# A change to a kernel

A Trainium2 kernel in raw Bass. Each change is traced through the code before it is run; then its result is given, and at the end why.

## The inputs

From the reference program:

~~~python
D_MODEL = 1024
BATCH = 1
SEQ = 1024
DEPTH = 1
CHUNK = 64
N_META = 16
SSD_PAD = (-N_META) % CHUNK
D_MIX = 2 * D_MODEL
D_A = D_MIX // 4
D_B = D_MIX // 2
D_C = D_MIX // 4
CONV_A_K = 3
SSM_HEAD_DIM = 64
SSM_HEADS = D_B // SSM_HEAD_DIM
SSM_GROUPS = 2
SSM_HPG = SSM_HEADS // SSM_GROUPS
SSM_STATE = 128
SSM_CONV_K = 4
CONF_K = 31
NORM_EPS = 1e-6
LN_EPS = 1e-5
IN_SIZES = [D_A, D_A, D_A, D_A,
            D_B, D_B, SSM_GROUPS * SSM_STATE, SSM_GROUPS * SSM_STATE, SSM_HEADS,
            D_C, D_C, D_C]
N_IN = int(sum(IN_SIZES))
IN_SPLITS = [int(v) for v in np.cumsum(IN_SIZES)[:-1]]
kernel_name = "hybrid_conv_ssd_conformer_trunk"
_drawn_inputs = setup_inputs
def setup_inputs(seed: int = 0) -> dict:
    key = jax.random.key(seed)
    ks = jax.random.split(key, 20)
    f32 = jnp.float32
    x = jax.random.normal(ks[0], (BATCH, SEQ, D_MODEL), f32)
    meta = jax.random.normal(ks[1], (N_META, D_MODEL), f32)
    pre_g = 1.0 + 0.05 * jax.random.normal(ks[2], (DEPTH, D_MODEL), f32)
    post_g = 1.0 + 0.05 * jax.random.normal(ks[3], (DEPTH, D_MODEL), f32)
    w_in = jax.random.normal(ks[4], (DEPTH, D_MODEL, N_IN), f32) * D_MODEL ** -0.5
    w_out = jax.random.normal(ks[5], (DEPTH, D_MIX, D_MODEL), f32) * D_MIX ** -0.5
    conv_a_w = jax.random.normal(ks[6], (DEPTH, CONV_A_K, D_A), f32) * CONV_A_K ** -0.5
    n_xbc = D_B + 2 * SSM_GROUPS * SSM_STATE
    ssm_conv_w = jax.random.normal(ks[7], (DEPTH, SSM_CONV_K, n_xbc), f32) * SSM_CONV_K ** -0.5
    ssm_conv_b = 0.02 * jax.random.normal(ks[8], (DEPTH, n_xbc), f32)
    dt0 = jnp.exp(jax.random.uniform(ks[9], (DEPTH, SSM_HEADS), f32, math.log(1e-3), math.log(1e-1)))
    dt_bias = dt0 + jnp.log(-jnp.expm1(-dt0))
    a_log = jnp.log(jax.random.uniform(ks[10], (DEPTH, SSM_HEADS), f32, 1.0, 16.0))
    d_skip = 1.0 + 0.1 * jax.random.normal(ks[11], (DEPTH, SSM_HEADS), f32)
    ssm_norm_g = 1.0 + 0.05 * jax.random.normal(ks[12], (DEPTH, D_B), f32)
    conf_conv_w = jax.random.normal(ks[13], (DEPTH, CONF_K, D_C), f32) * CONF_K ** -0.5
    conf_conv_b = 0.02 * jax.random.normal(ks[14], (DEPTH, D_C), f32)
    conf_ln_g = 1.0 + 0.05 * jax.random.normal(ks[15], (DEPTH, D_C), f32)
    conf_ln_b = 0.02 * jax.random.normal(ks[16], (DEPTH, D_C), f32)
    return {"x": x, "meta": meta, "pre_g": pre_g, "post_g": post_g, "w_in": w_in, "w_out": w_out,
            "conv_a_w": conv_a_w, "ssm_conv_w": ssm_conv_w, "ssm_conv_b": ssm_conv_b,
            "dt_bias": dt_bias, "a_log": a_log, "d_skip": d_skip, "ssm_norm_g": ssm_norm_g,
            "conf_conv_w": conf_conv_w, "conf_conv_b": conf_conv_b,
            "conf_ln_g": conf_ln_g, "conf_ln_b": conf_ln_b}
def setup_inputs(seed=0):
    import zlib
    import numpy as np
    out = dict(_drawn_inputs(seed))
    spreads = {}
    factors = {'ssm_conv_b': 3.322,
     'conf_conv_b': 8.0,
     'conf_ln_g': 5.828,
     'conf_ln_b': 27.045,
     'ssm_norm_g': 3.367}
    for name, (base, spread) in spreads.items():
        noise = np.random.default_rng([zlib.crc32(name.encode()), seed]).standard_normal(out[name].shape)
        drawn = base * np.exp(spread * noise) if base else spread * noise
        out[name] = __import__('jax').numpy.asarray(drawn.astype(out[name].dtype))
    for name, factor in factors.items():
        out[name] = (out[name] * factor).astype(out[name].dtype)
    return out
~~~

## The kernel

This version passes the check below. Parts that the changes do not touch are left out, as marked.

~~~python
from contextlib import ExitStack
import concourse.bass as bass
from concourse import mybir
ALU = mybir.AluOpType
ACT = mybir.ActivationFunctionType
F32 = mybir.dt.float32
F32R = mybir.dt.float32r
P = 128
D = 1024
META = 16
SEQ = 1024
L = META + SEQ
# ... lines 13 to 16 left out
N_A, N_B, N_C = D_A // P, D_B // P, D_C // P
N_Y = N_A + N_B + N_C
HEADS, HD = 16, 64
GROUPS = 2
HPG = HEADS // GROUPS
GT = N_B // GROUPS
KA, KS, KC = 3, 4, 31
# ... lines 24 to 29 stand in the diff
    def __init__(self, before, rounds, slots, chunks, banks=None):
        self.rounds, self.slots, self.chunks = rounds, slots, chunks
        self.tile0 = before.tile0 + before.rounds * len(before.slots) if before else 0
        self.chunk0 = before.chunk0 + before.rounds * before.per_round if before else 0
        self.loads0 = [before.loads0[s] + before.rounds * before.slots.count(s) if before else 0 for s in range(3)]
        self.per_round = sum(map(len, chunks))
        self.banks = banks or [q % 3 for q in range(self.per_round)]
    def tile(self, i, p):
        return self.tile0 + i * len(self.slots) + p
    def chunk(self, i, q):
        return self.chunk0 + i * self.per_round + q
    def first(self, p):
        return sum(map(len, self.chunks[:p]))
    def loads(self, i, p):
        s = self.slots[p]
        return self.loads0[s] + i * self.slots.count(s) + self.slots[:p + 1].count(s)
# ... lines 46 to 52 stand in the diff
BY_TOKEN = (6, 7)
N_TILES = PH_OUT.tile(2, 0)
N_CHUNKS = PH_OUT.chunk0
OUT_K = [4, 5, 6, 7, 8, 9, 10, 11, 0, 1, 2, 3, 12, 13, 14, 15]
PRM = {}
for _name, _n in [("pre_g", KD), ("ssm_w", 12 * (KS + 1)), ("conf_w", 4 * (KC + 1)),
                  ("ln_g", 4), ("ln_b", 4), ("gain", N_Y), ("d_skip", N_B), ("a_log", HEADS),
                  ("conv_a", 4 * KA), ("dt_bias", 1), ("norm_eps", 1), ("ln_eps", 1)]:
    PRM[_name] = (sum(n for _, n in PRM.values()), _n)
N_PRM = sum(n for _, n in PRM.values())
def hybrid_mixer_kernel(nc, xT, x, w_tiles, params, post_g, acum_dram, out):
# ... lines 64 to 71 left out
    PAD_C = KC - 1 - META
# ... lines 73 to 105 left out
    prm, cur_ssm, cur_conf, cur_a = (small[n] for n in ("prm", "cur_ssm", "cur_conf", "cur_a"))
    dts, cur_dt, a_neg, dt_dec, r_b, ssq, ssq0, r_out, r_in, r_c, credits = (
        small[n] for n in ("dts", "cur_dt", "a_neg", "dt_dec", "r_b", "ssq", "ssq0", "r_out", "r_in", "r_c", "credits"))
    W = o
# ... lines 110 to 112 left out
    dt_cm = at("dt_cm", W + 9088, [HEADS, L])
    acum_rows = at("acum_rows", W + 8368, [HEADS, SEQ])
    NDT = (TOK + 1) * HEADS
    sp = [at(f"sp{n}", W + 10144 + NDT * n, [P, NDT]) for n in range(6)]
# ... lines 117 to 129 left out
    PAD_A = KA - 1
    t1 = at("t1", W + 6272, [P, PAD_A + SEQ + 8])
    t2 = at("t2", W + 7320, [P, L])
    ytmp = at("ytmp", W + 9392, [P, GT, P])
# ... lines 134 to 144 left out
    ps = ctx.enter_context(nc.psum_tensor("ps", [P, 8, HALF], F32))
    bB, bX, bS, bY, bO = 3, 4, 5, 6, 7
    def prm_col(name, j=0, n=1):
        return prm[:, PRM[name][0] + j:PRM[name][0] + j + n]
    def sem(name):
        return ctx.enter_context(nc.semaphore(name))
    prm_in, w_in = sem("prm_in"), [sem(f"w_in{s}") for s in range(3)]
    xch_in = [sem(f"xch_in{n}") for n in range(3)]
    consts = sem("consts")
    sq_done, sq_summed, stat_done, sd_done, diag_done, rbc_done, hn_done, hhi_done, h_ready = map(
        sem, ("sq_done", "sq_summed", "stat_done", "sd_done", "diag_done", "rbc_done", "hn_done", "hhi_done", "h_ready"))
    whi_done, wlo_done = sem("whi_done"), sem("wlo_done")
    in_done, in_evac = sem("in_done"), sem("in_evac")
    dve_step = sem("dve_step")
    dtT_done, dt_abs, dt_act, sp_abs, dt_den, dt_ready = map(
        sem, ("dtT_done", "dt_abs", "dt_act", "sp_abs", "dt_den", "dt_ready"))
    cum_done, cum_copied, diff_done, dec_done, cumT_done, rows_ready, rows_saved = map(
        sem, ("cum_done", "cum_copied", "diff_done", "dec_done", "cumT_done", "rows_ready", "rows_saved"))
    meta_ready = sem("meta_ready")
# ... lines 164 to 171 stand in the diff
              "cnorm_done", "csilu_done", "yc_done"))
    zb_done, sqs_done, bms_done, bsd_done, rb_done = map(sem, ("zb_done", "sqs_done", "bms_done", "bsd_done", "rb_done"))
    yhi_done, ylo_done, out_done, pass_done, part_done, sum_done = map(
        sem, ("yhi_done", "ylo_done", "out_done", "pass_done", "part_done", "sum_done"))
    ssq_done, ssq0_done, osd_done, x_tm_in, pg_in, scaled_done, fin_done, saved = (
        sem("ssq_done"), sem("ssq0_done"), sem("osd_done"), [sem("x_tm_in0"), sem("x_tm_in1")], sem("pg_in"),
        sem("scaled_done"), sem("fin_done"), [sem("saved0"), sem("saved1")])
    def y_f32(k, a=0, n=SEQ):
        if k < N_A:
            return y_a[:, k, a:a + n]
        if k < N_A + N_B:
            return xbc[:, k - N_A, META + a:META + a + n]
        return y_c[:, k - N_A - N_B, a:a + n]
    def y_rest(k, a=0, n=SEQ):
        if k < N_A:
            return lo_a[:, k, a:a + n]
        if k < N_A + N_B:
            return lo_b[:, k - N_A, META + a:META + a + n]
# ... lines 190 to 192 left out
    def banks(b, n):
# ... lines 194 to 196 left out
    def _(eng):
# ... lines 198 to 200 left out
        for n, (a, w) in enumerate(FULL):
            eng.dma_start(x_in[:, :, a:a + w], xT[:, :, a:a + w]).then_inc(xch_in[n], 16)
            if n == 0:
                eng.dma_start(prm[:], params).then_inc(prm_in, 16)
            load_w(PH_FIRST.slots[n], n)
        def next_w(ph, i, p):
            eng.wait_ge(in_done, ph.chunk(i, ph.first(p)))
            last = p + 1 == len(ph.slots)
            load_w(0 if last else ph.slots[p + 1], ph.tile(i, p + 1))
        eng.wait_ge(in_done, 7)
        load_w(0, PH_XC.tile0)
        with eng.Fori(0, PH_XC.rounds) as i:
            for p in range(5):
                next_w(PH_XC, i, p)
        for p in range(3):
            next_w(PH_X3, 0, p)
# ... lines 217 to 223 stand in the diff
                src = acum_dram[HPG * g:HPG * (g + 1), bass.ds(m * P, P)]
                eng.dma_start(e[g][:], src.partition_broadcast(P)).then_inc(e_in[g], 16)
        def load_rows_by_channel(m):
            eng.wait_ge(ssm_silu, CREDIT + 12)
            eng.wait_ge(y_done, CREDIT + m * GROUPS)
            for h in range(2):
                src = acum_dram[h:HEADS:2, bass.ds(m * P, P)]
                eng.dma_start(ea[HD * h:HD * (h + 1)], src.partition_broadcast(HD)).then_inc(ea_in, 16)
        with eng.Fori(0, PH_AS.rounds) as j:
            load_rows(j * 2)
            next_w(PH_AS, j, 0)
            load_rows_by_channel(j * 2)
            next_w(PH_AS, j, 1)
            load_rows(j * 2 + 1)
            next_w(PH_AS, j, 2)
            load_rows_by_channel(j * 2 + 1)
            next_w(PH_AS, j, 3)
# ... lines 241 to 253 left out
        for n in range(1, 16):
# ... lines 255 to 257 left out
            else:
                eng.wait_ge(in_done, N_CHUNKS - (2 if n == 1 else 0))
# ... lines 260 to 275 left out
    def _(eng):
# ... lines 277 to 282 left out
        eng.memset(sp[0][:], -1e4).then_inc(consts, 1)
        eng.wait_ge(consts, 7)
        eng.affine_select(out=ident[:], in_=ident[:], compare_op=ALU.not_equal, fill=1.0, base=0,
                          pattern=[[-1, P]], channel_multiplier=1).then_inc(consts, 1)
        eng.affine_select(out=tri[:], in_=tri[:], compare_op=ALU.is_ge, fill=0.0, base=0,
                          pattern=[[1, P]], channel_multiplier=-1).then_inc(consts, 1)
        eng.affine_select(out=mask4[:, 2:4, :], in_=mask4[:, 2:4, :], compare_op=ALU.is_ge, fill=0.0, base=0,
                          pattern=[[0, 2], [1, P]], channel_multiplier=-1).then_inc(consts, 1)
    @block.scalar
    def _(eng):
        act = eng.activation
        def split_w(slot, loads, n=1):
            eng.wait_ge(w_in[slot], loads * 16)
            act(w_hi[:, slot, :], w_raw[:, slot, :], ACT.Copy).then_inc(whi_done, 1)
# ... lines 297 to 301 left out
        def evac(ph, i, q, dst, func=ACT.Copy, rows=P, bias=0.0):
            p = next(p for p in range(len(ph.slots) - 1, -1, -1) if q >= ph.first(p))
            a, w = ph.chunks[p][q - ph.first(p)]
            eng.wait_ge(in_done, ph.chunk(i, q) + 1)
            act(dst, ps[0:rows, ph.banks[q], 0:w], func, bias=bias).then_inc(in_evac, 1)
        eng.wait_ge(prm_in, 16)
        act(credits[:, 8:9], prm_col("norm_eps"), ACT.Sqrt).then_inc(ssm_silu, 1)
        def squares(n):
            a, w = FULL[n]
            eng.wait_ge(xch_in[n], 16)
            act(sq_in[:, :, a:a + w], x_in[:, :, a:a + w], ACT.Square).then_inc(sq_done, 1)
        def rms(n):
            eng.wait_ge(stat_done, n + 1)
            act(r_in[:, 3 * n:3 * n + 3], ps[:, bO, 3 * n:3 * n + 3], ACT.Sqrt, bias=prm_col("norm_eps")).then_inc(sd_done, 1)
        def head_in(n):
            a, w = FULL[n]
            eng.wait_ge(hn_done, n + 1)
            act(h_hi[:, :, a:a + w], x_in[:, :, a:a + w], ACT.Copy).then_inc(hhi_done, 1)
# ... lines 320 to 329 stand in the diff
        squares(0)
        split_w(0, 1)
        rms(0)
        squares(1)
        head_in(0)
        rms(1)
        split_w(1, 1)
        squares(2)
        split_w(2, 1)
        head_in(1)
        rms(2)
        first_out(0)
# ... lines 342 to 352 stand in the diff
            for q, (a, w) in enumerate(FULL):
                evac(ph, i, 3 * n + q, xr[n][:, KS - 1 + a:KS - 1 + a + w])
                if q == 0 and between:
                    between()
        def ssm_act(r, n):
            eng.wait_ge(ssm_conv, CREDIT + 3 * r + n + 1)
            act(xbc[:, bass.ds(3 * r + n, 1), :].rearrange("p o l -> p (o l)"), acc[n][:], ACT.Silu).then_inc(ssm_silu, 1)
        with eng.Fori(0, PH_XC.rounds) as i:
            ph = PH_XC
# ... lines 362 to 367 left out
            for q, (a, w) in enumerate(FULL):
                evac(ph, i, 9 + q, sg[:, a:a + w], ACT.Sigmoid)
            split_next(ph, i, 4)
            for q, (a, w) in enumerate(FULL):
                evac(ph, i, 12 + q, u4[:, bass.ds((i + 1) * U_STRIDE + (PAD_C + a), w)])
                if q == 0:
                    ssm_act(i, 2)
        ssm_tile(PH_X3, 0, 3, 0)
        eng.wait_ge(diff_done, 1)
        act(dts[:, 2], dts[:, 2], ACT.Exp).then_inc(dec_done, 1)
        act(dts[:, 3], dts[:, 3], ACT.Exp).then_inc(dec_done, 1)
        ssm_tile(PH_X3, 0, 3, 1, lambda: ssm_act(3, 0))
        ssm_tile(PH_X3, 0, 3, 2, lambda: ssm_act(3, 1))
        ssm_act(3, 2)
        eng.wait_ge(ssm_silu, CREDIT + 12)
        with eng.Fori(0, PH_AS.rounds) as j:
            ph = PH_AS
            def stage_x(m):
                eng.wait_ge(turn_done, CREDIT + m * GROUPS)
                act(xs_st[:], xbc[:, 0:N_B, bass.ds(m * P + META, P)], ACT.Copy).then_inc(staged, 1)
            def stage_bc(m):
                eng.wait_ge(scan_done, CREDIT + m * GROUPS)
                act(bc_st[:], xbc[:, N_B:12, bass.ds(m * P + META, P)], ACT.Copy).then_inc(staged, 1)
            def exps(m):
                for g in range(GROUPS):
                    eng.wait_ge(seg_done, m * GROUPS + g + 1)
                    act(e[g][:], e[g][:], ACT.Exp).then_inc(exp_done, 1)
            def exp_off(m):
                eng.wait_ge(ea_in, (m + 1) * 32)
                act(ea[:], ea[:], ACT.Exp).then_inc(ea_exp, 1)
            m = j * 2
            stage_x(m)
            stage_bc(m)
# ... lines 401 to 417 stand in the diff
                if q == 1:
                    stage_bc(m + 1)
            split_next(ph, j, 2)
            eng.wait_ge(au_done, j + 1)
            for q in range(2):
                a, w = REAL[q]
                evac(ph, j, 6 + q, t2[:, a:a + w])
# ... lines 425 to 429 left out
            for q in range(2):
                a, w = REAL[q]
                evac(ph, j, 8 + q, t1[:, a - META:a - META + w], ACT.Silu)
# ... lines 433 to 435 left out
        def gate_z(ph, i, r, p):
            split_next(ph, i, p)
            if p < 2:
                eng.wait_ge(zb_done, CREDIT + 2 * r)
            for q in range(2):
                a, w = REAL[q]
                if p < 2:
                    evac(ph, i, 2 * p + q, zt[p][:, a - META:a - META + w], ACT.Silu)
# ... lines 444 to 448 left out
        act(r_c[:], ps[:, bX, 0:TOK], ACT.Sqrt, bias=prm_col("ln_eps")).then_inc(csd_done, 1)
        gate_z(PH_Z0, 0, 0, 2)
        for n in range(N_C):
            eng.wait_ge(cnorm_done, n + 1)
            act(y_c[:, n, :], y_c[:, n, :], ACT.Silu, scale=prm_col("ln_g", n), bias=prm_col("ln_b", n)).then_inc(csilu_done, 1)
# ... lines 454 to 456 left out
        def head(n):
            k = OUT_K[n]
            act(y_hi[:, k, :], y_f32(k), ACT.Copy, scale=prm_col("gain", k)).then_inc(yhi_done, 1)
# ... lines 460 to 462 left out
        eng.wait_ge(in_done, N_CHUNKS)
        head(0)
        head(1)
        for n in range(1, 4):
# ... lines 467 to 469 left out
            if n == 1:
                eng.wait_ge(bms_done, 1)
                act(r_b[:], ps[:, bO, 0:TOK], ACT.Sqrt, bias=prm_col("norm_eps")).then_inc(bsd_done, 1)
# ... lines 473 to 478 left out
        def mean_squares(h, t):
            eng.wait_ge(sum_done, CREDIT + TOK * h + t + 1)
# ... lines 481 to 484 left out
        for h in range(2):
# ... lines 486 to 489 left out
            for t in range(TOK):
                eng.wait_ge(pass_done, 2 * TOK * h + t + 1)
                if h:
                    eng.wait_ge(sum_done, CREDIT + t + 1)
                act(part[:, t, :], ps[:, t, :], ACT.Copy, scale=r_b[:, t:t + 1]).then_inc(part_done, 1)
            for n in range(5, 8):
                out_w(8 * h + n)
            if h == 0:
# ... lines 498 to 502 left out
                act(ssq0[:], ssq[:, 0:TOK], ACT.Identity, scale=1.0 / D, bias=prm_col("norm_eps")).then_inc(ssq0_done, 1)
        eng.wait_ge(ssq0_done, 1)
        for t in range(TOK):
            mean_squares(1, t)
            eng.wait_ge(ssq_done, TOK + t + 1)
            act(r_out[:, t:t + 1], ssq[:, TOK + t:TOK + t + 1], ACT.Sqrt, scale=1.0 / D, bias=ssq0[:, t:t + 1]).then_inc(osd_done, 1)
    @block.tensor
    def _(eng):
        mm = eng.matmul
        def products(s, bank, a, w):
            for k in range(KD):
                hi, lo = w_hi[:, s, k * P:(k + 1) * P], w_lo[:, s, k * P:(k + 1) * P]
# ... lines 515 to 518 left out
            last.then_inc(in_done, 1)
        def chunk(ph, i, p, q, bank, a, w):
            if q == ph.first(p):
                eng.wait_ge(wlo_done, ph.tile(i, p) + 1)
            eng.wait_ge(in_evac, ph.chunk(i, q) - 2)
            products(ph.slots[p], bank, a, w)
        def tile(ph, i, p, between=()):
# ... lines 526 to 531 left out
        def stats(n):
            eng.wait_ge(sq_summed, n + 1)
            for c, a in enumerate(stat_tokens(*FULL[n])):
                last = mm(ps[:, bO, 3 * n + c:3 * n + c + 1], sq_in[:, 0, a:a + P], ones_d[:, 0:1], start=True, stop=True)
            last.then_inc(stat_done, 1)
        def spread(n):
            eng.wait_ge(diag_done, n + 1)
            for c, a in enumerate(stat_tokens(0, FULL[n][1])):
                last = mm(ps[:, 4 + n, a:a + P], ones[:], diag_in[:, c, :], start=True, stop=True)
            last.then_inc(rbc_done, 1)
        def first(n, p):
            eng.wait_ge(h_ready, n + 1)
            if n == 0:
                eng.wait_ge(wlo_done, p + 1)
            else:
                eng.wait_ge(in_evac, 3 * n + p - 2)
            products(p, p, *FULL[n])
        stats(0)
        spread(0)
        stats(1)
        spread(1)
        first(0, 0)
        first(0, 1)
# ... lines 555 to 569 stand in the diff
        def cumulate():
            eng.wait_ge(dt_ready, 1)
            mm(ps[:, bX, 0:NDT], tri[:], sp[3][:], start=True, stop=True)
            mm(ps[:, bX, 256:256 + NDT], ones[:], sp[3][:], start=True, stop=True).then_inc(cum_done, 1)
        def turn_cumulated():
            eng.wait_ge(cum_copied, 1)
            for m in range(TOK):
                last = eng.transpose(ps[0:HEADS, bS + m // 4, P * (m % 4):P * (m % 4 + 1)], dts[:, 1, m + 1, :], ident[:])
            last.then_inc(cumT_done, 1)
        def turn_meta():
            eng.wait_ge(ssm_silu, CREDIT + N_B + GROUPS)
            eng.wait_ge(diff_done, 1)
            for g in range(GROUPS):
                eng.transpose(ps[0:META, bO, P * g:P * (g + 1)], xbc[:, N_B + g, 0:META], ident[:])
            for t in range(N_B):
                last = eng.transpose(ps[0:META, bB + t // GT, P * (t % GT):P * (t % GT + 1)], xbc[:, t, 0:META], ident[:])
            last.then_inc(turn_done, 1)
        tile(PH_X3, 0, 0, [cumulate])
        tile(PH_X3, 0, 1, [turn_cumulated])
        tile(PH_X3, 0, 2, [turn_meta])
        eng.wait_ge(meta_ready, 1 + GROUPS)
        eng.wait_ge(rows_ready, 1)
        for g in range(GROUPS):
            last = mm(ps[:, bS + g, :], b_meta[:, g, :], xdt0[:, HPG * g:HPG * (g + 1), :].rearrange("p h d -> p (h d)"),
                      start=True, stop=True)
        last.then_inc(scan_done, 1)
        with eng.Fori(0, PH_AS.rounds) as j:
            def turn(m, g, first=False):
                if g == 0:
                    eng.wait_ge(staged, 2 * m + 2)
                    if first:
                        eng.wait_ge(in_evac, PH_AS.chunk(j, 0))
                    else:
                        eng.wait_ge(bcb_done, m)
                    for b in range(GROUPS):
                        eng.transpose(ps[:, bB, P * b:P * (b + 1)], bc_st[:, b, :], ident[:])
                    for b in range(GROUPS):
                        mm(ps[:, bB, P * (2 + b):P * (3 + b)], bc_st[:, b, :], bc_st[:, 2 + b, :], start=True, stop=True)
                eng.wait_ge(xd_done, CREDIT + m * GROUPS + g)
                for t in range(GT):
                    last = eng.transpose(ps[:, bX, P * t:P * (t + 1)], xs_st[:, GT * g + t, :], ident[:])
# ... lines 611 to 617 stand in the diff
                if g == 0:
                    eng.wait_ge(bcb_done, m + 1)
                eng.wait_ge(st_done, m * GROUPS + g + 1)
                for t in range(GT):
                    mm(ps[:, bO, P * t:P * (t + 1)],
                       state[:, HPG * g + 2 * t:HPG * g + 2 * t + 2, :].rearrange("p h d -> p (h d)"),
                       bc_st[:, 2 + g, :], start=True, stop=True)
                mm(ps[:, bS, :], b_cb[:, g, :], xdd[g][:].rearrange("p h d -> p (h d)"),
                   start=True, stop=True).then_inc(scan_done, 1)
            m = j * 2
            tile(PH_AS, j, 0, [lambda: turn(m, 0, True), lambda: turn(m, 1), None])
            tile(PH_AS, j, 1, [lambda: scan(m, 0), lambda: scan(m, 1), lambda: turn(m + 1, 0)])
            tile(PH_AS, j, 2, [lambda: turn(m + 1, 1), None])
            tile(PH_AS, j, 3, [lambda: scan(m + 1, 0), lambda: scan(m + 1, 1)])
        eng.wait_ge(conf_done, 3 + PH_AS.rounds)
        eng.wait_ge(in_evac, PH_Z0.chunk0)
        eng.wait_ge(xd_done, CREDIT + 2 * TOK)
# ... lines 635 to 654 left out
        eng.wait_ge(sqs_done, CREDIT + N_B)
# ... lines 656 to 658 left out
        eng.wait_ge(in_evac, N_CHUNKS)
        with eng.Fori(0, 2) as h:
            def out_products(n, kk, t, opens=False, closes=False):
                k, s = OUT_K[2 * n + kk], PH_OUT.slots[n]
                hi, lo = w_hi[:, s, HALF * kk:HALF * (kk + 1)], w_lo[:, s, HALF * kk:HALF * (kk + 1)]
# ... lines 664 to 667 left out
            for n in range(BY_TOKEN[0]):
                eng.wait_ge(wlo_done, PH_OUT.tile(h, n) + 1)
                for kk in range(2):
                    opens, closes = (n, kk) in ((0, 0), (4, 0)), (n, kk) == (3, 1)
                    eng.wait_ge(ylo_done, 2 * n + kk + 1)
                    for t in range(TOK):
                        if opens:
                            if n == 0:
                                if t == bO:
                                    eng.wait_ge(bsd_done, 1)
                                eng.wait_ge(sum_done, CREDIT + h * (t + 1))
# ... lines 679 to 693 left out
    def _(eng):
# ... lines 695 to 705 left out
        steps = Steps()
        def step(ins):
            ins.then_inc(dve_step, 1)
            steps.n += 1
        def after(n=None):
            eng.wait_ge(dve_step, steps.value(n))
        def rest_w(slot, tile):
            eng.wait_ge(whi_done, tile + 1)
# ... lines 714 to 720 stand in the diff
            eng.wait_ge(sq_done, n + 1)
            for half in (4, 2, 1):
                ins = eng.tensor_tensor(sq_in[:, 0:half, a:a + w], sq_in[:, 0:half, a:a + w], sq_in[:, half:2 * half, a:a + w], ALU.add)
                if half > 1:
                    step(ins)
                    after()
                else:
                    ins.then_inc(sq_summed, 1)
        def inverse(n):
            r = r_in[:, 3 * n:3 * n + 3]
            eng.wait_ge(sd_done, n + 1)
            step(eng.reciprocal(r, r))
            if n:
                eng.wait_ge(rbc_done, n)
            after()
            eng.tensor_tensor(diag_in[:], ident[:].unsqueeze(1).broadcast_to([P, 3, P]),
                              r.unsqueeze(2).broadcast_to([P, 3, P]), ALU.mult).then_inc(diag_done, 1)
        def normal(n):
            a, w = FULL[n]
            eng.wait_ge(rbc_done, n + 1)
            for k in range(KD):
                last = eng.scalar_tensor_tensor(x_in[:, k, a:a + w], x_in[:, k, a:a + w], prm_col("pre_g", k), ps[:, 4 + n, 0:w],
# ... lines 743 to 752 left out
        rest_w(0, 0)
# ... lines 754 to 758 left out
        rest_w(1, 1)
        normal(1)
        rest_w(2, 2)
# ... lines 762 to 766 left out
        for b in range(3):
            step(eng.memset(xr[b][:, 0:KS - 1], 0.0))
        for n in range(N_C):
            step(eng.memset(u4[:, U_STRIDE * n:U_STRIDE * n + PAD_C], 0.0))
        def gated(evacuated, n):
            eng.wait_ge(in_evac, evacuated)
# ... lines 773 to 780 stand in the diff
        eng.tensor_copy(sp[0][:, HEADS:NDT], ps[:, bO, HEADS:NDT]).then_inc(dt_abs, 1)
# ... lines 782 to 787 stand in the diff
        step(eng.reciprocal(sp[1][:], sp[1][:]))
        after()
        step(eng.tensor_tensor(sp[1][:], sp[1][:], sp[2][:], ALU.mult))
        after()
        step(eng.tensor_tensor(sp[2][:], sp[1][:], sp[1][:], ALU.mult))
        after()
        step(eng.tensor_scalar(sp[3][:], sp[2][:], 1.0 / 15, None, ALU.mult))
        for c in (13, 11, 9, 7, 5, 3):
            after()
            step(eng.scalar_tensor_tensor(sp[3][:], sp[3][:], 1.0 / c, sp[2][:], ALU.add, ALU.mult))
        after()
        step(eng.scalar_tensor_tensor(sp[3][:], sp[3][:], 1.0, sp[1][:], ALU.add, ALU.mult))
        after()
        dt_all = dts[:, 0].rearrange("p c h -> p (c h)")
        step(eng.scalar_tensor_tensor(dt_all, sp[3][:], 2.0, sp[5][:], ALU.mult, ALU.add))
        after()
        eng.wait_ge(dt_act, 2)
        eng.scalar_tensor_tensor(sp[3][:].rearrange("p (c h) -> p c h", h=HEADS), dts[:, 0], -1.0,
                                 a_neg[:].unsqueeze(1).broadcast_to([P, TOK + 1, HEADS]), ALU.mult, ALU.mult).then_inc(dt_ready, 1)
        XC_TAPS = 28
        AS_TAPS = (KC - 3) // PH_AS.rounds
# ... lines 809 to 820 left out
        def late_tap(r, k):
            w = prm_col("conf_w", r * (KC + 1), KC + 1)
            dst, src = y_c[:, r, :], u4[:, U_STRIDE * r + k:U_STRIDE * r + k + SEQ]
            after(conf_at[r])
            if k == 0:
                ins = eng.tensor_scalar(dst, src, w[:, 0:1], w[:, KC:KC + 1], ALU.mult, ALU.add)
            else:
                ins = eng.scalar_tensor_tensor(dst, src, w[:, k:k + 1], dst, ALU.mult, ALU.add)
            if k == KC - 1:
                ins.then_inc(conf_done, 1)
            else:
                step(ins)
                conf_at[r] = steps.n
        ssm_at = [0]
        def ssm_start(ph, i, r, n):
            eng.wait_ge(in_evac, ph.chunk(i, 3 * n + 3))
            eng.wait_ge(ssm_silu, CREDIT + 3 * r)
        def ssm_tap(n, k, ssm_w):
            dst, src, w = acc[n][:], xr[n][:, k:k + L], ssm_w[:, n * (KS + 1):(n + 1) * (KS + 1)]
            after(ssm_at[0])
            if k == 0:
                step(eng.tensor_scalar(dst, src, w[:, 0:1], w[:, KS:KS + 1], ALU.mult, ALU.add))
            elif k < KS - 1:
                step(eng.scalar_tensor_tensor(dst, src, w[:, k:k + 1], dst, ALU.mult, ALU.add))
            else:
                eng.scalar_tensor_tensor(dst, src, w[:, k:k + 1], dst, ALU.mult, ALU.add).then_inc(ssm_conv, 1)
            ssm_at[0] = steps.n
        XC_STEPS = 3 + XC_TAPS + 3 * (KS - 1)
        with eng.Fori(0, PH_XC.rounds) as i:
# ... lines 850 to 852 left out
            eng.wait_ge(ssm_conv, CREDIT + 3 * i)
            step(eng.tensor_copy(cur_ssm[:], prm[:, bass.ds(i * (3 * (KS + 1)) + PRM["ssm_w"][0], 3 * (KS + 1))]))
            conf_at[0:2] = [steps.n, steps.n]
            ssm_at[0] = steps.n
            for k in range(0, 3):
                conf_tap(i, k, cur_conf)
            rest_next(ph, i, 0)
            for k in range(3, 8):
                conf_tap(i, k, cur_conf)
            for n in range(3):
                ssm_start(ph, i, i, n)
                for k in range(KS):
                    ssm_tap(n, k, cur_ssm)
                    conf_tap(i, 8 + KS * n + k, cur_conf)
                    if k == 1:
                        rest_next(ph, i, n + 1)
            for k in range(20, 24):
                conf_tap(i, k, cur_conf)
            rest_next(ph, i, 4)
            for k in range(24, XC_TAPS):
                conf_tap(i, k, cur_conf)
            after()
            yc = y_c[:, bass.ds(i, 1), :].rearrange("p o l -> p (o l)")
            step(eng.tensor_tensor(yc, yc, odd[:], ALU.add))
            gated(ph.chunk(i, 15), i + 1)
        steps.leave(PH_XC.rounds)
# ... lines 879 to 887 stand in the diff
        eng.tensor_copy(flat[1], ps[:, bX, 0:NDT]).then_inc(cum_copied, 1)
        step(eng.tensor_copy(flat[3], ps[:, bX, 256:256 + NDT]))
# ... lines 890 to 926 stand in the diff
            m = j * 2
            def segs(m, g):
                eng.wait_ge(e_in[g], m * 16 + 16)
                for h in range(HPG):
                    ins = eng.tensor_scalar(e[g][:, h, :], e[g][:, h, :], cur_dt[:, 1, HPG * g + h:HPG * g + h + 1], 0.0,
                                            ALU.subtract, ALU.min)
                ins.then_inc(seg_done, 1)
            def expand(m, g):
                eng.wait_ge(turn_done, CREDIT + m * GROUPS + g + 1)
                hs = slice(HPG * g, HPG * (g + 1))
                eng.tensor_tensor(xd[g][:], ps[:, bX, :].rearrange("p (h d) -> p h d", d=HD),
                                  cur_dt[:, 0, hs].unsqueeze(2).broadcast_to([P, HPG, HD]), ALU.mult).then_inc(xd_done, 1)
                if g == 0:
                    eng.tensor_tensor(b_cb[:], ps[:, bB, :].rearrange("p (a c) -> p a c", a=4), mask4[:], ALU.mult).then_inc(bcb_done, 1)
                eng.wait_ge(xd_done, CREDIT + m * GROUPS + g + 1)
                step(eng.tensor_tensor(xdd[g][:], xd[g][:], cur_dt[:, 2, hs].unsqueeze(2).broadcast_to([P, HPG, HD]), ALU.mult))
            def mix(m, g):
                eng.wait_ge(exp_done, m * GROUPS + g + 1)
                eng.wait_ge(bcb_done, m + 1)
                eng.tensor_tensor(e[g][:], e[g][:], b_cb[:, 2 + g, :].unsqueeze(1).broadcast_to([P, HPG, P]), ALU.mult).then_inc(m_done, 1)
            def current(m):
                eng.wait_ge(st_done, m * GROUPS + 1)
# ... lines 949 to 954 stand in the diff
                step(eng.tensor_tensor(ytmp[:], ps[:, bO, :].rearrange("p (t l) -> p t l", t=GT), ea[:, GT * g:GT * (g + 1), :], ALU.mult))
# ... lines 956 to 964 stand in the diff
                                                   ALU.mult, ALU.add)
                ins.then_inc(y_done, 1)
            def last_conf(k0, k1):
                dst = y_c[:, 3, :]
                for k in range(k0, k1):
                    if k == 0:
                        step(eng.tensor_copy(cur_conf[:, 0:AS_TAPS], prm[:, bass.ds(j * AS_TAPS + (PRM["conf_w"][0] + 3 * (KC + 1) + 3), AS_TAPS)]))
                        eng.wait_ge(conf_done, j + 3)
                        conf_at[3] = steps.n
                    after(conf_at[3])
                    ins = eng.scalar_tensor_tensor(dst, u4[:, bass.ds(j * AS_TAPS + (3 * U_STRIDE + 3 + k), SEQ)],
                                                   cur_conf[:, k:k + 1], dst, ALU.mult, ALU.add)
                    if k == AS_TAPS - 1:
                        ins.then_inc(conf_done, 1)
                    else:
                        step(ins)
                        conf_at[3] = steps.n
            current(m)
            segs(m, 0)
            expand(m, 0)
            segs(m, 1)
            rest_next(ph, j, 0)
# ... lines 987 to 1001 stand in the diff
            s = META - PAD_A
            eng.tensor_tensor(t1[:, 0:PAD_A + SEQ], t1[:, 0:PAD_A + SEQ], t2[:, s:L], ALU.mult).then_inc(au_done, 1)
            expand(m + 1, 1)
            mix(m + 1, 0)
            mix(m + 1, 1)
            last_conf(5, AS_TAPS)
# ... lines 1008 to 1010 left out
            after()
            step(eng.tensor_scalar(ya, t1[:, 0:SEQ], cur_a[:, 0:1], None, ALU.mult))
            after()
            step(eng.scalar_tensor_tensor(ya, t1[:, 1:1 + SEQ], cur_a[:, 1:2], ya, ALU.mult, ALU.add))
            after()
            eng.scalar_tensor_tensor(ya, t1[:, 2:2 + SEQ], cur_a[:, 2:3], ya, ALU.mult, ALU.add).then_inc(aconv_done, 1)
            finish(m + 1, 0)
            rest_next(ph, j, 3)
            eng.wait_ge(in_evac, ph.chunk(j, 8))
            eng.wait_ge(aconv_done, j + 1)
            eng.tensor_tensor(ya, ya, t2[:, META:L], ALU.mult).then_inc(ab_done, 1)
            finish(m + 1, 1)
            eng.wait_ge(in_evac, ph.chunk(j, 10))
            eng.wait_ge(ab_done, CREDIT + j + 1)
            eng.tensor_tensor(ya, ya, t1[:, 0:SEQ], ALU.mult).then_inc(ya_done, 1)
        steps.leave(PH_AS.rounds)
        eng.wait_ge(cmean_done, 1)
        for n in range(N_C):
            eng.tensor_tensor(y_c[:, n, :], y_c[:, n, :], banks(bB, 2), ALU.subtract).then_inc(cmid_done, 1)
        eng.memset(sqs[:], 0.0).then_inc(sqs_done, 1)
        def gate(ph, i, r):
            for p in range(2):
                rest_next(ph, i, p)
                eng.wait_ge(in_evac, ph.chunk(i, 2 * p + 2))
                yb = xbc[:, bass.ds(2 * r + p, 1), META:L].rearrange("p o l -> p (o l)")
                eng.tensor_tensor(yb, yb, zt[p][:], ALU.mult).then_inc(zb_done, 1)
                eng.wait_ge(zb_done, CREDIT + 2 * r + p + 1)
                eng.wait_ge(sqs_done, CREDIT + 2 * r + p)
                step(eng.tensor_tensor(sqb[:], yb, yb, ALU.mult))
                after()
                eng.tensor_tensor(sqs[:], sqs[:], sqb[:], ALU.add).then_inc(sqs_done, 1)
# ... lines 1042 to 1049 left out
        for n in range(N_C):
            eng.tensor_tensor(y_c[:, n, :], y_c[:, n, :], banks(bY, 2), ALU.mult).then_inc(cnorm_done, 1)
# ... lines 1052 to 1078 left out
        def add_branches(h, t):
# ... lines 1080 to 1083 left out
            eng.tensor_tensor(branches[t % 2][:], ps[:, t, :], part[:, t, :], ALU.add).then_inc(sum_done, 1)
            eng.wait_ge(sum_done, CREDIT + TOK * h + t + 1)
            eng.tensor_tensor(ob[:, t, HALF * h:HALF * (h + 1)], branches[t % 2][:], pg[:, HALF * h:HALF * (h + 1)],
                              ALU.mult).then_inc(scaled_done, 1)
        def finish_rows(t):
# ... lines 1089 to 1093 left out
            after()
            eng.scalar_tensor_tensor(ob[:, t, :], ob[:, t, :], r, x_tm[:, t, :], ALU.mult, ALU.add).then_inc(fin_done, 1)
# ... lines 1096 to 1107 left out
def kernel(**inputs):
    import numpy as np
    import concourse.bacc as bacc
    from concourse import mybir as mb
    from concourse.bass_utils import run_bass_kernel_spmd
    f = {k: np.asarray(v) for k, v in inputs.items()}
    x = np.ascontiguousarray(f["x"])
    tokens = np.concatenate([f["meta"], x[0]], axis=0)
    x_cm = np.ascontiguousarray(tokens.T.reshape(KD, P, L).transpose(1, 0, 2))
# ... lines 1117 to 1123 stand in the diff
            cols += [c_g + P * (i + 1), c_a + P * (i + 1)]
    for j in range(4):
        cols += [a + P * j for a in (a_c, a_x, a_b, a_z)]
    for j in range(4):
        cols += [b_z + P * (2 * j), b_z + P * (2 * j + 1), c_z + P * j]
    tiles = [w_in[:, c:c + P].reshape(KD, P, P).transpose(1, 0, 2).reshape(P, KD * P) for c in cols]
# ... lines 1130 to 1140 left out
    def put(name, value):
        at, n = PRM[name]
        params[:, at:at + n] = value
    put("pre_g", chan(f["pre_g"][0]))
    put("ssm_w", chan(np.concatenate([f["ssm_conv_w"][0], f["ssm_conv_b"]])))
# ... lines 1146 to 1166 left out
~~~

## The check

Each version is built for the chip and then run in the instruction-level simulator with its race detector on. The run must end, and the outputs must be finite and agree with the reference within bounds. A version can fail by a data race, a semaphore race, a deadlock, NaN or inf, wrong values, a read of memory that it has not written, or a refusal by the build. The simulator fills memory that was never written with NaN and refuses most reads of bytes that still belong to an earlier tile.

## Change 1, to the kernel above

~~~diff
--- before.py
+++ after.py
@@ -24,6 +24,7 @@
 HALF = 512
 NORM_EPS, LN_EPS = 1e-6, 1e-5
 FULL = [(0, 348), (348, 346), (694, 346)]
+TAIL = [(META - (KA - 1), 342), (META - (KA - 1) + 342, 342), (META - (KA - 1) + 684, 342)]
 REAL = [(META, HALF), (META + HALF, HALF)]
 CREDIT = 1
 class Phase:
@@ -46,7 +47,7 @@
 PH_FIRST = Phase(None, 1, [0, 1, 2], [FULL] * 3)
 PH_XC = Phase(PH_FIRST, 3, [0, 1, 2, 0, 1], [FULL] * 5)
 PH_X3 = Phase(PH_XC, 1, [0, 1, 2], [FULL] * 3)
-PH_AS = Phase(PH_X3, 4, [0, 1, 0, 1], [FULL, FULL, REAL, REAL], [0, 1, 2, 0, 1, 2, 0, 1, 2, 3])
+PH_AS = Phase(PH_X3, 4, [0, 1, 0, 1], [TAIL, TAIL, REAL, REAL], [0, 1, 2, 0, 1, 2, 0, 1, 2, 3])
 PH_Z0 = Phase(PH_AS, 1, [0, 1, 2], [REAL] * 3)
 PH_Z = Phase(PH_Z0, 3, [0, 1, 2], [REAL] * 3)
 PH_OUT = Phase(PH_Z, 2, [0, 1, 2, 0, 1, 0, 2, 1], [[]] * 8)
@@ -164,8 +165,8 @@
     ssm_conv, ssm_silu, u_done, conf_done = map(sem, ("ssm_conv", "ssm_silu", "u_done", "conf_done"))
     e_in, ea_in = [sem("e_in0"), sem("e_in1")], sem("ea_in")
     staged, seg_done, exp_done, ea_exp = map(sem, ("staged", "seg_done", "exp_done", "ea_exp"))
-    turn_done, bcb_done, xd_done, m_done, scan_done, y_done, st_done = map(
-        sem, ("turn_done", "bcb_done", "xd_done", "m_done", "scan_done", "y_done", "st_done"))
+    turn_done, bcb_done, xd_done, m_done, scan_done, y_read, y_done, st_done = map(
+        sem, ("turn_done", "bcb_done", "xd_done", "m_done", "scan_done", "y_read", "y_done", "st_done"))
     au_done, aconv_done, ab_done, ya_done = map(sem, ("au_done", "aconv_done", "ab_done", "ya_done"))
     cmean_done, cmid_done, csq_done, cvar_done, csd_done, cdiag_done, crbc_done, cnorm_done, csilu_done, yc_done = map(
         sem, ("cmean_done", "cmid_done", "csq_done", "cvar_done", "csd_done", "cdiag_done", "crbc_done",
@@ -217,7 +218,7 @@
         eng.wait_ge(rows_ready, 1)
         eng.dma_start(acum_dram, acum_rows[:]).then_inc(rows_saved, 16)
         eng.wait_ge(rows_saved, 16)
-        eng.wait_ge(scan_done, CREDIT)
+        eng.wait_ge(ssm_conv, CREDIT + 11)
         def load_rows(m):
             for g in range(GROUPS):
                 eng.wait_ge(scan_done, CREDIT + m * GROUPS)
@@ -320,10 +321,15 @@
         def first_out(n):
             a, w = FULL[n]
             for p, (dst, func, rows, bias) in enumerate([
+                    (dt_cm[:, a:a + w], ACT.Identity, HEADS, prm[0:HEADS, PRM["dt_bias"][0]:PRM["dt_bias"][0] + 1]),
                     (sg[:, a:a + w], ACT.Sigmoid, P, 0.0),
-                    (dt_cm[:, a:a + w], ACT.Identity, HEADS, prm[0:HEADS, PRM["dt_bias"][0]:PRM["dt_bias"][0] + 1]),
                     (u4[:, PAD_C + a:PAD_C + a + w], ACT.Copy, P, 0.0)]):
                 if (n, p) == (2, 2):
+                    eng.wait_ge(dt_abs, 1)
+                    act(sp[1][:], sp[0][:], ACT.Abs).then_inc(sp_abs, 1)
+                    eng.wait_ge(sp_abs, 1)
+                    act(sp[2][:], sp[1][:], ACT.Exp, scale=-1.0).then_inc(dt_act, 1)
+                    act(a_neg[:], prm_col("a_log", 0, HEADS), ACT.Exp).then_inc(dt_act, 1)
                     split_w(0, 2)
                 eng.wait_ge(in_done, 3 * n + p + 1)
                 act(dst, ps[0:rows, p, 0:w], func, bias=bias).then_inc(in_evac, 1)
@@ -342,11 +348,6 @@
         head_in(2)
         first_out(1)
         first_out(2)
-        eng.wait_ge(dt_abs, 1)
-        act(sp[1][:], sp[0][:], ACT.Abs).then_inc(sp_abs, 1)
-        eng.wait_ge(sp_abs, 1)
-        act(sp[2][:], sp[1][:], ACT.Exp, scale=-1.0).then_inc(dt_act, 1)
-        act(a_neg[:], prm_col("a_log", 0, HEADS), ACT.Exp).then_inc(dt_act, 1)
         def ssm_tile(ph, i, r, n, between=None):
             split_next(ph, i, n)
             eng.wait_ge(ssm_conv, CREDIT + 3 * r)
@@ -401,17 +402,15 @@
             split_next(ph, j, 0)
             eng.wait_ge(ya_done, CREDIT + j)
             for q in range(3):
-                a, w = FULL[q]
-                lo, s = max(a, META - PAD_A), META - PAD_A
-                eng.wait_ge(in_done, ph.chunk(j, q) + 1)
-                act(t1[:, lo - s:a + w - s], ps[:, ph.banks[q], lo - a:w], ACT.Copy).then_inc(in_evac, 1)
+                a, w = TAIL[q]
+                evac(ph, j, q, t1[:, a - TAIL[0][0]:a - TAIL[0][0] + w])
                 if q == 1:
                     exps(m)
             exp_off(m)
             split_next(ph, j, 1)
             eng.wait_ge(ab_done, CREDIT + j)
             for q in range(3):
-                a, w = FULL[q]
+                a, w = TAIL[q]
                 evac(ph, j, 3 + q, t2[:, a:a + w])
                 if q == 0:
                     stage_x(m + 1)
@@ -555,15 +554,17 @@
         stats(2)
         first(0, 2)
         spread(2)
-        for n in (1, 2):
-            for p in range(3):
-                first(n, p)
-        eng.wait_ge(in_evac, 8)
+        for p in range(3):
+            first(1, p)
+        first(2, 0)
+        first(2, 1)
+        eng.wait_ge(in_evac, 7)
         eng.transpose(ps[0:META, bO, 0:HEADS], dt_cm[:, 0:META], ident[0:HEADS, 0:HEADS])
         for m in range(TOK):
             last = eng.transpose(ps[:, bO, HEADS * (m + 1):HEADS * (m + 2)], dt_cm[:, META + m * P:META + (m + 1) * P],
                                  ident[0:HEADS, 0:HEADS])
         last.then_inc(dtT_done, 1)
+        first(2, 2)
         with eng.Fori(0, PH_XC.rounds) as i:
             for p in range(5):
                 tile(PH_XC, i, p)
@@ -611,7 +612,7 @@
                 last.then_inc(turn_done, 1)
             def scan(m, g):
                 eng.wait_ge(m_done, m * GROUPS + g + 1)
-                eng.wait_ge(y_done, CREDIT + m * GROUPS + g)
+                eng.wait_ge(y_read, CREDIT + m * GROUPS + g)
                 for h in range(HPG):
                     mm(ps[HD * (h % 2):HD * (h % 2 + 1), bY, P * (h // 2):P * (h // 2 + 1)], xd[g][:, h, :], e[g][:, h, :],
                        start=True, stop=True)
@@ -714,7 +715,7 @@
             eng.tensor_tensor(w_lo[:, slot, :], w_raw[:, slot, :], w_hi[:, slot, :].bitcast(F32), ALU.subtract).then_inc(wlo_done, 1)
         def rest_next(ph, i, p):
             rest_w(ph.slots[p + 1] if p + 1 < len(ph.slots) else 0, ph.tile(i, p + 1))
-        for n, s in enumerate((y_done, xd_done, ssm_conv, ya_done, ab_done, zb_done, sum_done)):
+        for n, s in enumerate((y_done, y_read, xd_done, ssm_conv, ya_done, ab_done, zb_done, sum_done)):
             eng.memset(credits[:, n:n + 1], 0.0).then_inc(s, 1)
         def sum_squares(n):
             a, w = FULL[n]
@@ -773,8 +774,6 @@
             u = u4[:, bass.ds(n * U_STRIDE + PAD_C, L)]
             eng.tensor_tensor(u, u, sg[:], ALU.mult).then_inc(u_done, 1)
             eng.wait_ge(u_done, n + 1)
-        rest_w(0, PH_XC.tile0)
-        gated(PH_XC.chunk0, 0)
         eng.wait_ge(dtT_done, 1)
         eng.wait_ge(consts, 10)
         step(eng.tensor_copy(sp[0][0:META, 0:HEADS], ps[0:META, bO, 0:HEADS]))
@@ -782,6 +781,8 @@
         eng.wait_ge(dt_abs, 1)
         after()
         step(eng.tensor_scalar(sp[5][:], sp[0][:], 0.0, None, ALU.max))
+        rest_w(0, PH_XC.tile0)
+        gated(PH_XC.chunk0, 0)
         eng.wait_ge(dt_act, 1)
         step(eng.tensor_scalar(sp[1][:], sp[2][:], 2.0, None, ALU.add))
         after()
@@ -879,9 +880,8 @@
         conf_at[:], ssm_at[0] = [steps.n] * N_C, steps.n
         ssm_w = prm_col("ssm_w", 9 * (KS + 1), 3 * (KS + 1))
         ph = PH_X3
-        for k in range(2):
-            late_tap(3, k)
-            late_tap(k, XC_TAPS)
+        late_tap(3, 0)
+        late_tap(0, XC_TAPS)
         rest_next(ph, 0, 0)
         eng.wait_ge(cum_done, 1)
         flat = [dts[:, n].rearrange("p c h -> p (c h)") for n in range(4)]
@@ -890,37 +890,45 @@
         eng.wait_ge(cum_copied, 1)
         after()
         eng.tensor_tensor(flat[2], flat[3], flat[1], ALU.subtract).then_inc(diff_done, 1)
+        late_tap(3, 1)
+        late_tap(1, XC_TAPS)
         late_tap(3, 2)
+        ssm_start(ph, 0, 3, 0)
+        ssm_tap(0, 0, ssm_w)
         late_tap(2, XC_TAPS)
+        ssm_tap(0, 1, ssm_w)
         eng.wait_ge(cumT_done, 1)
         eng.tensor_copy(acum_rows[:], ps[0:HEADS, bS:bS + 2, :].rearrange("p b c -> p (b c)")).then_inc(rows_ready, 1)
+        ssm_tap(0, 2, ssm_w)
+        rest_next(ph, 0, 1)
+        ssm_tap(0, 3, ssm_w)
         eng.wait_ge(dec_done, 2)
         step(eng.tensor_tensor(dt_dec[0:META, :], dts[0:META, 0, 0, :], dts[0:META, 2, 0, :], ALU.mult))
-        ssm_start(ph, 0, 3, 0)
-        for k in range(KS):
-            ssm_tap(0, k, ssm_w)
-            if k < 3:
-                late_tap(k, XC_TAPS + 1)
-            if k == 1:
-                rest_next(ph, 0, 1)
+        dt_dec_at = steps.n
+        for r in range(3):
+            late_tap(r, XC_TAPS + 1)
         ssm_start(ph, 0, 3, 1)
-        for k in range(KS):
-            ssm_tap(1, k, ssm_w)
-            if k < 3:
-                late_tap(k, XC_TAPS + 2)
+        ssm_tap(1, 0, ssm_w)
+        late_tap(0, XC_TAPS + 2)
+        ssm_tap(1, 1, ssm_w)
         eng.wait_ge(turn_done, CREDIT)
         eng.tensor_copy(b_meta[:].rearrange("p g n -> p (g n)"), ps[0:META, bO, 0:2 * P]).then_inc(meta_ready, 1)
+        after(dt_dec_at)
         for g in range(GROUPS):
             eng.tensor_tensor(xdt0[:, HPG * g:HPG * (g + 1), :], ps[0:META, bB + g, :].rearrange("p (h d) -> p h d", d=HD),
                               dt_dec[0:META, HPG * g:HPG * (g + 1)].unsqueeze(2).broadcast_to([META, HPG, HD]),
                               ALU.mult).then_inc(meta_ready, 1)
+        ssm_tap(1, 2, ssm_w)
+        late_tap(1, XC_TAPS + 2)
+        ssm_tap(1, 3, ssm_w)
+        late_tap(2, XC_TAPS + 2)
         rest_next(ph, 0, 2)
         ssm_start(ph, 0, 3, 2)
         for k in range(KS):
             ssm_tap(2, k, ssm_w)
         eng.wait_ge(scan_done, CREDIT)
         eng.tensor_copy(state[:].rearrange("p h d -> p (h d)"), banks(bS, 2)).then_inc(st_done, 1)
-        AS_STEPS = 2 * (1 + GROUPS * (1 + 3)) + 1 + (KA - 1) + 1 + (AS_TAPS - 1)
+        AS_STEPS = 2 * (1 + GROUPS * (1 + 2)) + 1 + (KA - 1) + 1 + (AS_TAPS - 1)
         with eng.Fori(0, PH_AS.rounds) as j:
             steps.enter(j, AS_STEPS)
             ph = PH_AS
@@ -949,6 +957,7 @@
                 step(eng.tensor_copy(cur_dt[:], dts[:, :, bass.ds(m + 1, 1), :].rearrange("p a o h -> p a (o h)")))
                 after()
             def finish(m, g):
+                eng.wait_ge(y_done, CREDIT + m * GROUPS + g)
                 eng.wait_ge(scan_done, CREDIT + m * GROUPS + g + 1)
                 if g == 0:
                     eng.wait_ge(ea_exp, m + 1)
@@ -956,9 +965,9 @@
                 st = state[:, HPG * g:HPG * (g + 1), :]
                 step(eng.tensor_tensor(st, st, cur_dt[:, 3, HPG * g:HPG * (g + 1)].unsqueeze(2).broadcast_to([P, HPG, HD]), ALU.mult))
                 after()
-                step(eng.tensor_tensor(ytmp[:], ytmp[:], ps[:, bY, :].rearrange("p (t l) -> p t l", t=GT), ALU.add))
+                eng.tensor_tensor(ytmp[:], ytmp[:], ps[:, bY, :].rearrange("p (t l) -> p t l", t=GT), ALU.add).then_inc(y_read, 1)
                 eng.tensor_tensor(st, st, ps[:, bS, :].rearrange("p (h d) -> p h d", d=HD), ALU.add).then_inc(st_done, 1)
-                after()
+                eng.wait_ge(y_read, CREDIT + m * GROUPS + g + 1)
                 for t in range(GT):
                     dst = xbc[:, GT * g + t, bass.ds(m * P + META, P)]
                     ins = eng.scalar_tensor_tensor(dst, dst, prm_col("d_skip", GT * g + t), ytmp[:, t, :],
@@ -987,15 +996,16 @@
             expand(m, 1)
             mix(m, 0)
             mix(m, 1)
-            last_conf(0, 3)
+            last_conf(0, 2)
+            finish(m, 0)
             rest_next(ph, j, 1)
-            finish(m, 0)
+            last_conf(2, 4)
             finish(m, 1)
             current(m + 1)
             segs(m + 1, 0)
             expand(m + 1, 0)
             segs(m + 1, 1)
-            last_conf(3, 5)
+            last_conf(4, 5)
             rest_next(ph, j, 2)
             step(eng.tensor_copy(cur_a[:, 0:KA], prm[:, bass.ds(j * KA + PRM["conv_a"][0], KA)]))
             eng.wait_ge(in_evac, ph.chunk(j, 6))
@@ -1117,7 +1127,7 @@
     w_in = f["w_in"][0]
     a_b, a_c, a_x, a_z, b_z, b_x, _, _, dt, c_a, c_g, c_z = (
         0, 512, 1024, 1536, 2048, 3072, 4096, 4352, 4608, 4624, 5136, 5648)
-    cols = [c_g, dt, c_a]
+    cols = [dt, c_g, c_a]
     for i in range(4):
         cols += [b_x + P * (3 * i + n) for n in range(3)]
         if i < 3:
~~~

### Trace

1. The diff, hunk by hunk.
- `TAIL` is added, and PH_AS tiles 0 and 1 use it instead of `FULL`.
- A semaphore `y_read` is added.
- The DMA queue's `scan_done` wait becomes `ssm_conv` at `CREDIT + 11`.
- `first_out`: dt is evacuated first, from bank 0, and sg from bank 1; the ACT work on `sp` moves inside at (2, 2).
- ACT evacuations in PH_AS write `t1` and `t2` through `TAIL`.
- PE: the dt transposes into bO move before `first(2, 2)`, with the `in_evac` wait lowered from 8 to 7.
- `scan` waits on `y_read`, not `y_done`.
- The credits loop has eight columns.
- DVE: `rest_w` and `gated` move behind the dt copies.
- The PH_X3 DVE order is rearranged, and `AS_STEPS` is lowered.
- `finish` waits `y_done`, and its add increments `y_read`.
- The `last_conf` pieces move.
- Weight columns become `[dt, c_g, c_a]`.

2. `TAIL`. META - 2 = 14, so the chunks are (14, 342), (356, 342), (698, 342), ending at 1040 = L. `t1` receives columns 0..341, 342..683, 684..1025, which is PAD_A + SEQ = 1026. Its readers are `t1[:, 0:PAD_A + SEQ]` and taps ending at 2 + 1024: covered. `t2` receives 14..1039, and the product reads `t2[:, s:L]` with s = 14: covered. Columns 0..13 of `t2` have no printed reader; the later read is `t2[:, META:L]`. A width of 342 fits the 512 fp32 of one bank. The chunk count stays 3+3+2+2 = 10, so `ph.chunk` numbers and the ten banks are unchanged. The body of the PE `tile` is left out, but it already had to serve both FULL and REAL.

3. First phase, layout. Tile 0 now holds dt, and `first_out` reads rows 0..15 of bank 0 with the dt bias; sg comes from tile 1, u from tile 2. The column list agrees.

4. Does `in_evac >= 7` cover all of `dt_cm`? ACT's increments are three for n = 0, three for n = 1, then dt of n = 2 as the seventh. All three dt pieces are therefore complete. bO held the `stats` columns; ACT reads them in `rms(2)`, issued before `first_out(0)`, and the Trainium skill says the ScalarE queue is strict FIFO. The seventh evacuation follows that read.

5. Is there a cycle at (2, 2)? ACT waits `dt_abs`, which DVE gives after `dtT_done`. PE gives that after `first(2, 1)`, needing `in_evac` 3·2+1-2 = 5, and after `in_evac` 7. ACT has issued both. DVE no longer waits for `in_evac` 9 in `gated` before `dt_abs`; leaving it there would have closed a cycle. Next ACT does Abs, Exp and a_neg, then `split_w(0, 2)`. Its load is issued at `in_done` 7, when tile 0's last product `first(2, 0)` has finished, so slot 0 is free. PE's `first(2, 2)` needs `in_evac` 6. DVE's `rest_w(0, ...)` follows the split, then `gated` waits for 9 evacuations. This closes.

6. Data of the dt chain. DVE reads `sp[0]` for `sp[5]` after `dt_abs` and `after()`. ACT writes `sp[1]`, waits `sp_abs`, and writes `sp[2]`. DVE's overwrite of `sp[1]` follows `dt_act` 1, which is incremented by the Exp that read it. `a_neg` is used after `dt_act` 2. Ordered.

7. Credits. n = 0..7 write columns 0..7; ACT writes 8:9, so the tile has at least nine columns. `y_read` starts at 1. No printed line uses column 7.

8. PH_X3, first trip of `ssm_tap(0, *)`. `ssm_start(ph, 0, 3, 0)` waits three evacuations of tile 0; ACT does those before its `diff_done` wait, and PE's `cumulate` needs only `dt_ready`. `cumT_done` comes from tile 1, whose weights were finished by `rest_next(ph, 0, 0)`. The tap chain keeps `after(ssm_at[0])`. `dec_done` needs only `diff_done`, already given. No cycle.

9. DVE now waits `turn_done` between taps 1 and 2 of n = 1, before the `ssm_conv` increment. Can `turn_meta` need that increment? It waits `ssm_silu` at 1 + 8 + 2 = 11: credit, nine from PH_XC, and `ssm_act(3, 0)`, which needs `ssm_conv` 11 from `ssm_tap(0, 3)`, already issued. Tile 2's chunks need at most `in_evac` for the six chunks of tiles 0 and 1, which ACT reaches before `ssm_act(3, 1)`. Its weights came from `rest_next(ph, 0, 1)`. Closed.

10. `dt_dec` feeds `xdt0` after the new `after(dt_dec_at)`. The meta scan waits `meta_ready` 3 and `rows_ready`; the latter covers the `acum_rows` read of bS. Late taps: r = 3 has k = 0, 1, 2; r = 0, 1, 2 each have 28, 29, 30. None is lost, and `conf_done` gets its three.

11. The early meta scan weakens what `scan_done` 1 implies: it may now arrive before taps 2 and 3 of n = 1. Could the load of `e` overwrite something those taps read? Its address is in lines left out. The replacement wait is `ssm_conv` 12, reached by `ssm_tap(1, 3)`, so the old implication returns; `load_rows` itself still waits `scan_done` 1. Only `late_tap(2, 30)` slips behind that point; it touches `u4` and `y_c`, and `u4` still serves `last_conf`. Whether `e` shares those bytes is not printed. The queue needs no later load for tap (1, 3): PH_X3's `next_w` calls precede it.

12. `finish` and `scan`, m = 0, g = 0: `y_done` 1 and `y_read` 1 are credits. The ytmp product and state product are steps, then `after()`, then the add reads bY and gives `y_read` 2. The four xbc operations wait for `y_read` 2 and give `y_done` 2. The Trainium skill warns that DVE's drain does not make same-engine read-after-write safe; this wait does. At g = 1, `y_done` 2 protects `ytmp` from being overwritten under its readers.

13. Does PE's earlier release in `scan` damage a bank? bY is read before `y_read`. bO's reader is a step that `after()` completes before the add. bS is read by the state add, and `scan` waits `st_done` m·2+g+1, meaning the copy plus every earlier finish. For m = 1, g = 0 that is 3: copy and two finishes. For the last, m = 7, g = 1, it is 16. `xd`, `xdd` and `e` are rewritten behind `scan_done`. Closed.

14. `AS_STEPS`: each m has one current, two expands and two finishes of two steps, 1 + 2·3 = 7, twice 14. Add cur_a 1, KA-1 = 2, one copy, and 6 taps: 24. The printed loop has that number. `last_conf` covers 0-1, 2-3, 4, 5-6.

15. `finish(m, 0)` before `rest_next(ph, j, 1)`: `scan(m, 0)` sits in tile 1, whose weights came from `rest_next(ph, j, 0)`. Chunk 3 needs only chunks through 0 evacuated. `ea_exp` is issued before `split_next(ph, j, 1)`. `scan(m, 1)` needs `y_read` from that finish, and ACT's `stage_bc` follows. No cycle in the first trip; the last has the same credits.

16. Forecast: the riskiest new access is PE's early overwrite of bY, bO and bS, closed by `y_read` together with `st_done`. Next is the early `e` load, closed by `ssm_conv` 12 as far as printed. The hidden addresses of `e`, `xdt0` and `b_meta` leave a small risk of a race. No fault was found; the version should pass.

Verdict before the run: it passes the check (chance of passing: 85 in 100).

### Result

The version passed the check.

## Why change 1 passed

A near version failed with a data race:

~~~text
RaceCondition: Single-core race (core 0)
WRITE(ytmp_118) without proper synchronization with prior op READ(ytmp_118) which is DVE instruction #347, but this WRITE is only synchronized with DVE instructions through #346.
Prior Instruction I-4322 : DVE TensorScalarPtr out=[dt.float32@xbc_54_set:R[DVE_tmp_4320][[12480, 128], [1, 128]]] in=[dt.float32@xbc_54_set:R[DVE_tmp_4320][[12480, 128], [1, 128]], dt.float32@prm_70_set+220:[[259, 128], [1, 1]], dt.float32@ytmp_118_set:[[512, 128], [1, 128]]] op0=AluOpType.mult reverse0=False op1=AluOpType.add reverse1=False apply_transpose=False is_tensor_scalar_addr=False is_scalar_tensor_tensor=True is_tensor_tensor_scan=False negate_second_output=False 
[cut]
~~~

From that version to this one:

~~~diff
--- before.py
+++ after.py
@@ -958,4 +958,5 @@
                 after()
             def finish(m, g):
+                eng.wait_ge(y_done, CREDIT + m * GROUPS + g)
                 eng.wait_ge(scan_done, CREDIT + m * GROUPS + g + 1)
                 if g == 0:
~~~

The change lets `scan` start once bY is read: `eng.wait_ge(y_read, ...)` replaces the wait on `y_done`. Before, `scan` waited for the preceding finish's `y_done`, so the next finish's `scan_done` wait also proved that the preceding finish's four xbc operations had finished reading `ytmp`. With `y_read` that proof is gone: `scan_done` can arrive while those reads are still uncovered by any wait.

The line that restores it is `eng.wait_ge(y_done, CREDIT + m * GROUPS + g)` at the top of `finish`. For m = 0, g = 1 it needs 2, which the fourth xbc operation of g = 0 gives, before the next `ytmp` product.

The near version differs by that line alone. Its message names a write of `ytmp` against an earlier DVE read that takes xbc, prm and `ytmp`: the d_skip operation. The writer is not named; likely it is the `ytmp` product of the following `finish`. The rule is the checker's, shown in the message: DVE program order alone did not count as ordering.

Inside one finish, `y_read` orders the add before the d_skip reads. PE's reuse of bY waits for `y_read`; its reuse of bO and bS waits for `st_done`.

The trace in hindsight. The forecast was right. Step 12 decided it: it says that "At g = 1, `y_done` 2 protects `ytmp` from being overwritten under its readers", and the `y_done` wait at the top of `finish` is exactly what the near version loses. Recounted, 1 credit plus one finish gives 2. Step 13 closes the banks, and step 14's 24 agrees with the printed steps. 

Step 2 rested in part on the left-out body of `tile`, and step 11 on unprinted addresses of `e`. The result settles both for the simulator, not for a chip. Step 16 ranked PE's overwrite of the banks first, while the near version broke at `ytmp`, which step 12 had already closed.

To carry over. When a wait on another engine is moved to an earlier event, list what the old semaphore also proved at second hand, such as the reuse of a scratch buffer by the same DVE queue, and check that a wait, direct or at second hand, or an explicit drain still covers each.
